# A change to a kernel

A Trainium2 kernel in raw Bass. Each change is traced through the code before it is run; then its result is given, and at the end why.

## The inputs

From the reference program:

~~~python
D_MODEL = 2048
BATCH = 1
SEQ = 256
DEPTH = 1
N_BRANCHES = 3
POOL_WINDOWS = (2, 4, 8, 16)
N_POOL_GROUPS = 4
POOL_DIM = D_MODEL // 2
POOL_GROUP_DIM = POOL_DIM // N_POOL_GROUPS
CONV_DIM = D_MODEL // 2
CONV_WIDTH = 3
N_HEADS = 8
HEAD_DIM = 128
N_KV_HEADS = 2
GROUP = N_HEADS // N_KV_HEADS
ATTN_DIM = N_HEADS * HEAD_DIM
IDX_HEADS = 16
IDX_DIM = 64
TOPK_MAX = 256
Q_BLOCK = 128
NUM_BUCKETS = 32
MAX_EXACT = NUM_BUCKETS // 2
MAX_DISTANCE = 128
BRANCH_DIM = D_MODEL // 2
MLP_HIDDEN = 4 * D_MODEL
NORM_EPS = 1e-6
IN_SPLITS = (POOL_DIM, CONV_DIM, CONV_DIM, CONV_DIM, ATTN_DIM, N_KV_HEADS * HEAD_DIM,
             N_KV_HEADS * HEAD_DIM, IDX_HEADS * IDX_DIM, IDX_DIM, IDX_HEADS)
IN_WIDTH = sum(IN_SPLITS)
CTX_LEN = 256
GRID_W = 64
ATT_W = (3 * D_MODEL) // 4
N_Q_HEADS = ATT_W // HEAD_DIM
N_KV_HEADS_2 = 4
Q_PER_KV = N_Q_HEADS // N_KV_HEADS_2
KV_W = N_KV_HEADS_2 * HEAD_DIM
FNET_W = D_MODEL // 4
N_FNET_GROUPS = 4
FNET_GROUP = FNET_W // N_FNET_GROUPS
def setup_inputs(seed=0):
    out = dict(first_inputs(seed))
    for name, value in second_inputs(seed + 1).items():
        if name != "x":
            out[name + "_2"] = value
    return out
def setup_inputs(seed=0):
    import zlib
    import numpy as np
    out = dict(_drawn_inputs(seed))
    spreads = {}
    factors = {'ctx_2': 5.758,
     'b_ada_2': 8.0,
     'norm_g_2': 8.0,
     'q_norm_g_2': 8.0,
     'k_norm_g_2': 8.0,
     'final_g_2': 5.563}
    for name, (base, spread) in spreads.items():
        noise = np.random.default_rng([zlib.crc32(name.encode()), seed]).standard_normal(out[name].shape)
        drawn = base * np.exp(spread * noise) if base else spread * noise
        out[name] = __import__('jax').numpy.asarray(drawn.astype(out[name].dtype))
    for name, factor in factors.items():
        out[name] = (out[name] * factor).astype(out[name].dtype)
    return out
~~~

## The kernel

This version passes the check below. Parts that the changes do not touch are left out, as marked.

~~~python
import math
from contextlib import ExitStack
import numpy as np
import concourse.bass as bass
from concourse import mybir
from concourse.alu_op_type import AluOpType as ALU
ACT = mybir.ActivationFunctionType
AX = mybir.AxisListType.X
F32 = mybir.dt.float32
F32R = mybir.dt.float32r
D = 2048
# ... lines 12 to 18 stand in the diff
BIG = 1e30
PE, AC, DV, PO, SP = "pe", "act", "dve", "pool", "sp"
def constants():
    t = np.arange(256)
    pm = np.zeros((256, 4, 256), np.float64)
    for g, w in enumerate((2, 4, 8, 16)):
        for i in t:
            lo = max(i + 1 - w, 0)
            pm[lo:i + 1, g, i] = 1.0 / (i + 1 - lo)
            pm[i, g, i] -= 1.0
    pm = pm.reshape(2, 128, 4 * 256).transpose(1, 0, 2).reshape(128, 2048)
    onehot = np.zeros((32, 384), np.float32)
    for j in range(384):
        d = 255 - j
        if d >= 0:
            b = d if d < 16 else min(16 + int(math.log(d / 16) / math.log(8) * 16), 31)
# ... lines 35 to 38 left out
    ang = np.stack([(t // 64).astype(np.float32)[:, None] * inv, (t % 64).astype(np.float32)[:, None] * inv], 1)
    co, si = np.cos(ang.astype(np.float64)), np.sin(ang.astype(np.float64))
    rc = np.tile(np.stack([co, co], 2).reshape(256, 128), (1, 4))
    rs = np.tile(np.stack([-si, si], 2).reshape(256, 128), (1, 4))
    rc = rc.reshape(2, 128, 512).transpose(1, 0, 2).reshape(128, 1024)
    rs = rs.reshape(2, 128, 512).transpose(1, 0, 2).reshape(128, 1024)
    a = 2 * np.pi * (np.outer(t, t) % 256) / 256
    cs = np.concatenate([np.cos(a), np.sin(a)], 1).reshape(2, 128, 512).transpose(1, 0, 2).reshape(128, 1024)
    d = np.arange(128)
    b = 2 * np.pi * (np.outer(d, d) % 128) / 128
    cd = np.concatenate([np.cos(b), -np.sin(b)], 1) / math.sqrt(256 * 128)
    s5 = np.zeros((5, 130), np.float32)
    s5[:, 0] = (1, 0, 1, 0, 1)
    s5[:, 1] = (0, 1, 0, 1, 1)
    s5[:, 2:] = s5[:, 0:1]
    f = {"k_ident": np.eye(128), "k_flip": np.eye(128)[::-1], "k_pm": pm, "k_onehot": onehot, "k_cm": cm, "k_rc": rc, "k_rs": rs,
# ... lines 55 to 60 stand in the diff
        self.q = {e: [] for e in (PE, AC, DV, PO, SP)}
        self.seen = {e: {} for e in self.q}
        self.count = {}
        self.sems = {}
        for e in (PE, AC, DV, PO):
            self.new_sem(e)
    def new_sem(self, name):
        self.sems[name] = self.ctx.enter_context(self.nc.semaphore("s_" + name))
        self.count[name] = 0
        return name
    def wait(self, eng, *tokens):
        for t in tokens:
            if t is None:
                continue
            if isinstance(t, list):
# ... lines 76 to 82 left out
    def op(self, eng, fn, *tokens):
        self.wait(eng, *tokens)
        self.count[eng] += 1
        s = self.sems[eng]
        self.q[eng].append(lambda e: fn(e).then_inc(s, 1))
        return (eng, self.count[eng])
# ... lines 89 to 97 left out
class Pool:
    def __init__(self, bufs):
        self.free = [(b, []) for b in bufs]
    def put(self, b, *tokens):
        self.free.append((b, list(tokens)))
# ... lines 103 to 105 left out
        self.read = None
        self.ready = {}
class Job:
    def __init__(self, mode, op, w, kt0, nkt, cols, epilogue, need=(), gate=None):
        self.mode, self.op, self.w, self.kt0, self.nkt, self.cols = mode, op, w, kt0, nkt, cols
        self.epilogue, self.need = epilogue, need
        self.n = sum(c[1] for c in cols)
        self.banks = None
def program(nc, a, out, scratch_e, scratch_x):
    ctx = ExitStack()
    with ctx:
        ctx.enter_context(nc.allow_low_precision("float32 values are kept in two exact float32r parts"))
        p = Program(nc, ctx)
        base = nc.sbuf_base
        top = [(base + 63) // 64 * 64]
        def at(name, shape, off, dt=F32):
            return nc.alloc_sbuf_tensor_at(name, shape, dt, offset=off)
        def sb(name, shape, dt=F32):
            size = 4 * int(np.prod(shape[1:]))
            t = at(name, shape, top[0], dt)
            top[0] += (size + 31) // 32 * 32
            return t
        raw = [sb(f"raw{i}", [128, KC, 512]) for i in range(NRAW)]
        whi = [sb(f"whi{i}", [128, KC, 512], F32R) for i in range(NSPL)]
        wlo = [sb(f"wlo{i}", [128, KC, 512], F32R) for i in range(NSPL)]
        op0_at = top[0]
# ... lines 132 to 138 stand in the diff
        c4 = sb("c4", [128, 188], F32R)
        csil = sb("csil", [128, 32])
        abt = sb("abt", [128, 32, 2])
        acol = sb("acol", [128, 16, 2])
        a5 = sb("a5", [128, 512])
        s5 = sb("s5", [128, 130])
        gqk = sb("gqk", [128, 2, 128])
        mhalf = sb("mhalf", [128, 4])
        stat = sb("stat", [128, 420])
        ss_all = sb("ss_all", [128, 3, 2, 4])
        big = top[0]
        assert big + 72 * 1024 <= nc.sbuf_usable_end, (big, nc.sbuf_usable_end)
        def bg(name, shape, kb, dt=F32):
            return at(name, shape, big + int(kb * 1024), dt)
        qb = bg("qb", [128, 8, 256], 0)
# ... lines 154 to 157 left out
        bt = bg("bt", [128, 8, 256], 14)
# ... lines 159 to 161 left out
        mk = bg("mk", [128, 2, 256], 26)
# ... lines 163 to 186 left out
        zs = bg("zs", [128, 16, 256], 8)
        qt = bg("qt", [128, 12, 256], 24)
        ktx = bg("ktx", [128, 4, 256], 36)
        vx = bg("vx", [128, 2, 512], 40)
        rct = bg("rct", [128, 2, 512], 44)
        rst = bg("rst", [128, 2, 512], 48)
        ub = bg("ub", [128, 2, 512], 52)
        cst = bg("cst", [128, 2, 512], 56)
        cdt = bg("cdt", [128, 2, 128], 60)
        MG = Operand(bg("mgh", [128, 16, 256], 24, F32R), bg("mgl", [128, 16, 256], 40, F32R))
        ga = [bg(f"ga{i}", [128, 4, 256], 56 + 4 * i) for i in range(2)]
        gb = [bg(f"gb{i}", [128, 4, 256], 64 + 4 * i) for i in range(2)]
        gbc = bg("gbc", [128, 2048], 0)
        X2 = bg("X2", [128, 2, 2048], 8)
        fgb = at("fgb", [128, 2048], op1_at)
# ... lines 202 to 210 stand in the diff
        statn = [0]
        def load(name, dst, src, *tokens, eng=PO):
            R[name] = p.dma(eng, p.new_sem("d_" + name), dst, src, *tokens)
            return R[name]
        def col(n=2):
            i = statn[0]
            statn[0] += n
            assert statn[0] <= 420
            return stat[:, i:i + n]
        def dbg(name, ap, *toks):
            if DBG is not None:
                d = nc.dram_tensor("dbg_" + name, list(ap.shape), F32, kind="ExternalOutput").ap()
                p.dma(SP, p.new_sem("dbg_" + name), d, ap, *toks)
                DBG.append("dbg_" + name)
        def step():
            for t in list(tasks):
                if t[1] > 0:
                    t[1] -= 1
                    continue
                try:
                    n = next(t[0])
                    t[1] = (n or 1) - 1
                except StopIteration:
                    tasks.remove(t)
        def until(cond, what=""):
            n = 0
            while not cond():
# ... lines 238 to 243 stand in the diff
                n = next(gen)
                t[1] = (n or 1) - 1
                tasks.append(t)
            except StopIteration:
                pass
        def take(pool):
            while not pool.free:
                yield 1
            return pool.free.pop(0)
        def have(*names):
            while not all(n in R for n in names):
                yield 1
        def split(src, tok, hi, lo, *war, fast=False):
            if fast:
                t = p.op(DV, lambda e: e.tensor_copy(hi, src), tok, *war)
# ... lines 259 to 261 left out
        def rstd(dst, ss, tok, n=D):
            t = p.op(DV, lambda e: e.tensor_scalar(dst, ss, 1.0 / n, EPS, ALU.mult, ALU.add), tok)
            k = dst.shape[-1]
            return p.op(PO, lambda e: e.tensor_tensor(dst, dst, mhalf[:, 0:k], ALU.pow), t, R["mhalf"])
        def norm_rows(src, dst, junk, tok, *war):
            done = []
            sq = None
            for tt in range(2):
# ... lines 270 to 274 left out
                done.append(p.op(DV, lambda e, tt=tt, s=s: e.tensor_scalar(dst[:, tt, :], src[:, tt, :], s[:, 1:2], None, ALU.mult), t, *war))
            return done
        def to_operand(src, toks, a_of, b_of, op, *war, last=None):
            for kp in range(8):
                ps, fr = yield from take(misc)
# ... lines 280 to 287 left out
                tm, ftm = yield from take(tmp)
# ... lines 289 to 294 left out
                misc.put(ps, u)
                src2 = tm[:, :].rearrange("p (k t) -> p k t", k=2)
                z = split(src2, u, op.hi[:, 2 * kp:2 * kp + 2, :], op.lo[:, 2 * kp:2 * kp + 2, :], op.read, *war, fast=True)
                tmp.put(tm, z)
# ... lines 299 to 321 left out
        def setup():
            ps, fr = yield from take(misc)
# ... lines 324 to 327 left out
            misc.put(ps, R["vat"])
            z = p.op(DV, lambda e: e.memset(c4[:, :].bitcast(F32), 0.0))
            t = p.op(AC, lambda e: e.activation(csil[:, :], vbt[:, CC0:CC0 + 32], ACT.Sigmoid), R["vbt"])
            t = p.op(DV, lambda e: e.tensor_tensor(csil[:, :], csil[:, :], vbt[:, CC0:CC0 + 32], ALU.mult), t)
            cv = c4[:, 0:64].rearrange("p (k f) -> p f k", f=4)
            sv = csil[:, :].rearrange("p (f k) -> p f k", f=2)
            t = p.op(DV, lambda e: e.tensor_copy(cv[:, 0:2, :], sv), t, z)
            R["c4"] = p.op(DV, lambda e: e.tensor_tensor(cv[:, 2:4, :], sv, cv[:, 0:2, :].bitcast(F32), ALU.subtract), t)
            yield 3
            xn = yield from norm_rows(x0, x0, junk0[:, :], [R["x0"]] * 2)
            yield from to_operand(x0, xn, lambda kt: vat[:, kt:kt + 1], None, OP0, R["vat"], last="x0T")
        def done(job, *tokens):
            main.put(job.banks, *tokens)
        def ada(j):
            def run(job, t):
                b = job.banks
                if j >= 8:
                    yield from have("attn2")
# ... lines 346 to 352 stand in the diff
                    for m in range(4):
                        f = lambda e, m=m, ps=ps: e.matmul(ps[:, 2 * m:2 * m + 2], a5[0:5, 128 * m:128 * m + 128], s5[0:5, 0:2], start=True, stop=True)
                        t = p.op(PE, f, fr, u, tb, R["s5"])
                    v = p.op(DV, lambda e: e.tensor_copy(abt[:, 4 * j:4 * j + 4, :], ps[:, 0:8].rearrange("p (m f) -> p m f", m=4)), t)
                else:
                    t = p.op(PE, lambda e: e.matmul(ps[:, :], s5[0:5, 2:130], a5[0:5, :], start=True, stop=True), fr, u, tb, R["s5"])
                    o = gbc[:, 512 * (j - 8):512 * (j - 7)]
                    v = p.op(DV, lambda e: e.tensor_copy(o, ps[:, :]), t, R["attn2"])
                rows.put(0, t)
                R[f"ada{j}"] = v
                misc.put(ps, v)
                if j == 7:
                    n = vbt[:, NG0:NG0 + 16]
                    for f in range(2):
                        v = p.op(DV, lambda e, f=f: e.scalar_tensor_tensor(acol[:, :, f], abt[:, 16:32, f], 1.0, n, ALU.add, ALU.mult), v, R["vbt"])
                    R["acol"] = v
            return run
        def ev_copy(dst, name, *war):
            def run(job, t):
                nm = job.n // 128
                out_t = []
                for b in range((nm + 1) // 2):
                    k = min(2, nm - 2 * b)
                    o = dst[:, 2 * b:2 * b + k, :]
                    s = job.banks[b][:, 0:256 * k].rearrange("p (k t) -> p k t", k=k)
# ... lines 378 to 387 left out
        def ep_kk(job, t):
            b0, b1 = job.banks
# ... lines 390 to 395 left out
        def ep_vw(job, t):
            o = []
            for tt in range(2):
                b = job.banks[tt]
                o.append(p.op(AC, lambda e, b=b, tt=tt: e.activation(v1[:, tt, :], b[:, 0:256], ACT.Copy), t))
                o.append(p.op(DV, lambda e, b=b, tt=tt: e.tensor_scalar(wi[:, tt, :], b[:, 256:272], 0.25, None, ALU.mult), o[-1]))
# ... lines 402 to 406 left out
        def indexer():
            yield from have("qi0", "qi1", "k1", "v1", "cm")
# ... lines 409 to 411 left out
            for tt, par, i in units:
                nh, nk = (2, 256) if tt else (4, 128)
                hs = [par + 2 * (nh * i + j) for j in range(nh)]
                ps, fr = yield from take(misc)
                for j, h in enumerate(hs):
# ... lines 417 to 422 left out
                tm, ftm = yield from take(tmp)
                u = p.op(AC, lambda e, tm=tm, ps=ps: e.activation(tm[:, :], ps[:, :], ACT.Relu), t, ftm)
                misc.put(ps, u)
                for j, h in enumerate(hs):
                    s, r, w = sc[:, tt, 0:nk], tm[:, j * nk:(j + 1) * nk], wi[:, tt, h:h + 1]
                    if first[tt]:
                        first[tt] = False
                        v = p.op(DV, lambda e, s=s, r=r, w=w: e.tensor_scalar(s, r, w, None, ALU.mult), u, R["v1"])
                    else:
                        v = p.op(DV, lambda e, s=s, r=r, w=w: e.scalar_tensor_tensor(s, r, w, s, ALU.mult, ALU.add), u, last[tt])
                    last[tt] = v
                tmp.put(tm, v)
# ... lines 435 to 437 left out
            for tt in range(2):
                nk = 128 * (tt + 1)
                s, w, m = sc[:, tt, 0:nk], wk[:, tt, 0:nk], mk[:, tt, 0:nk]
# ... lines 441 to 449 left out
                v = p.op(DV, lambda e, s=s, m=m: e.tensor_scalar(m, s, -2e38, BIG, ALU.is_le, ALU.mult), v)
                v = p.op(DV, lambda e, c=c, m=m: e.scalar_tensor_tensor(m, m, -BIG, c, ALU.add, ALU.add), v)
            R["mk"] = v
        def bias_table():
# ... lines 454 to 456 left out
            ps, fr = yield from take(misc)
            t = p.op(PE, lambda e: e.matmul(ps[0:8, 0:384], a5[0:32, 0:8], oneh[0:32, :], start=True, stop=True), fr, rb, R["oneh"])
            rows.put(0, t)
            v = p.op(DV, lambda e: e.tensor_copy(erow[0:8, :], ps[0:8, 0:384]), t)
            misc.put(ps, v)
# ... lines 462 to 464 left out
        def pool_ep(j):
            def run(job, t):
                o = []
                for tt in range(2):
                    b = job.banks[tt]
                    o.append(p.op(AC, lambda e, b=b, tt=tt: e.activation(pu[:, tt, :], b[:, :], ACT.Copy), t, R.get("pu_free"), R["x0T"]))
                done(job, o)
                yield 1
                for g in range(2):
                    gg = 2 * j + g
                    ps, fr = yield from take(misc)
                    for ct in range(2):
                        for st in range(2):
                            f = lambda e, ct=ct, st=st, g=g, gg=gg, ps=ps: e.matmul(
                                ps[:, ct * 256:ct * 256 + 256], pu[:, st, g * 256 + ct * 128:g * 256 + ct * 128 + 128],
                                pm[:, st, gg, :], start=(st == 0), stop=(st == 1))
# ... lines 481 to 483 left out
                    tm, ftm = yield from take(tmp)
                    v = p.op(AC, lambda e, tm=tm, ps=ps: e.activation(tm[:, :], ps[:, :], ACT.Copy), u, ftm)
                    misc.put(ps, v)
                    yield 1
                    ps, fr = yield from take(misc)
# ... lines 489 to 495 left out
                    tn, ftn = yield from take(tmp)
# ... lines 497 to 500 left out
                    misc.put(ps, w)
                    tmp.put(tm, u)
                    z = split(tn[:, :].rearrange("p (k t) -> p k t", k=2), w, OP1.hi[:, 2 * gg:2 * gg + 2, :], OP1.lo[:, 2 * gg:2 * gg + 2, :])
                    tmp.put(tn, z)
# ... lines 505 to 508 left out
        def conv_u(job, t):
            o = []
            for b in range(2):
                s = job.banks[b][:, :].rearrange("p (k t) -> p k t", k=2)
# ... lines 513 to 517 left out
        def conv_c(blk):
            def run(job, t):
# ... lines 520 to 522 left out
                for b in range(2):
                    s = job.banks[b][:, :].rearrange("p (k t) -> p k t", k=2)
                    o.append(p.op(DV, lambda e, b=b, s=s: e.tensor_tensor(cz[:, 2 * b:2 * b + 2, 2:258], s, cu[:, 2 * b:2 * b + 2, :], ALU.mult), t, R["cu"], R.get("cz_free")))
                done(job, o)
                yield 1
                for c in range(4):
                    ct = 4 * blk + c
                    w = lambda k, ct=ct: vbt[:, CW0 + 8 * k + ct:CW0 + 8 * k + ct + 1]
                    v = p.op(DV, lambda e, c=c, w=w: e.tensor_scalar(cu[:, c, :], cz[:, c, 0:256], w(0), None, ALU.mult), o, R["cz0"], R["vbt"])
                    for k in (1, 2):
                        v = p.op(DV, lambda e, c=c, w=w, k=k: e.scalar_tensor_tensor(cu[:, c, :], cz[:, c, k:k + 256], w(k), cu[:, c, :], ALU.mult, ALU.add), v)
# ... lines 534 to 537 left out
        def conv_b(blk):
            def run(job, t):
                yield from have(f"cy{blk}")
                o = []
                for b in range(2):
                    tm, ftm = yield from take(tmp)
                    s = job.banks[b][:, :].rearrange("p (k t) -> p k t", k=2)
                    d = tm[:, :].rearrange("p (k t) -> p k t", k=2)
                    u = p.op(DV, lambda e, b=b, s=s, d=d: e.tensor_tensor(d, s, cu[:, 2 * b:2 * b + 2, :], ALU.mult), t, R[f"cy{blk}"], ftm)
# ... lines 547 to 549 left out
                    tmp.put(tm, z)
# ... lines 551 to 554 left out
        def dbg1():
            yield from have("x0T")
            dbg("hh", OP0.hi[:, :, :].bitcast(F32), R["x0T"], OP0.ready[15])
            dbg("vat", vat[:, :], R["vat"])
            dbg("vbt", vbt[:, :], R["vbt"])
            yield from have("qi0", "qi1")
            dbg("qi", qb[:, :, :], R["qi0"], R["qi1"])
            yield from have("v1")
            dbg("kt1", kt1[:, :, :], R["k1"]); dbg("kid", kid[:, :], R["k1"])
            dbg("v1", v1[:, :, :], R["v1"]); dbg("wi", wi[:, :, :], R["v1"])
            yield from have("mk")
            dbg("sc", mk[:, 1, :], R["mk"])
            yield from have("pool3", "cu_free", "q1", "q0")
            dbg("q", qb[:, :, :], R["q0"], R["q1"])
            dbg("yp", OP1.hi[:, :, :].bitcast(F32), OP1.ready[15], OP1.ready[7])
            yield from have("bt")
            dbg("bt", bt[:, :, :], R["bt"])
            yield from have("attn1")
# ... lines 573 to 579 stand in the diff
            for i in range(4):
                tm, ftm = yield from take(tmp)
                load(f"bt{i}", tm[:, :].rearrange("p (h s) -> p h s", h=2), bass.AP(scratch_e.tensor, 768 * i, [[1, 128], [384, 2], [1, 256]]), R["erow_w"], ftm)
                ps, fr = yield from take(misc)
                t = p.op(PE, lambda e, ps=ps, tm=tm: e.matmul(ps[:, :], flip[:, :], tm[:, :], start=True, stop=True), fr, R["flip"], R[f"bt{i}"])
                tmp.put(tm, t)
                v = p.op(AC, lambda e, ps=ps, i=i: e.activation(bt[:, 2 * i:2 * i + 2, :], ps[:, :].rearrange("p (h s) -> p h s", h=2), ACT.Copy), t, R["pool3"])
                misc.put(ps, v)
# ... lines 588 to 595 stand in the diff
                    o = (0, 128, 384)
                    nk = 128 * (tt + 1)
                    f = lambda e, tt=tt, nk=nk, ps=ps, g=g, h=h, o=o: e.matmul(
                        ps[:, o[tt]:o[tt + 1]], qb[:, h, tt * 128:tt * 128 + 128], kt1[:, g, 0:nk], start=True, stop=True)
                    t = p.op(PE, f, fr, R["q0"], R["q1"], R["k1"])
                yield 1
                tm, ftm = yield from take(tmp)
                st = col(8)
                r0 = []
                for tt in range(2):
                    nk = 128 * (tt + 1)
                    L = tm[:, o[tt]:o[tt + 1]]
                    bb = bt[:, h, 128 * (1 - tt):256]
                    v = p.op(DV, lambda e, L=L, bb=bb, ps=ps, tt=tt, o=o: e.scalar_tensor_tensor(
                        L, ps[:, o[tt]:o[tt + 1]], ATT_SCALE, bb, ALU.mult, ALU.add), t, ftm, R["bt"])
                    r0.append(v)
                misc.put(ps, r0)
                for tt in range(2):
                    nk = 128 * (tt + 1)
                    L = tm[:, o[tt]:o[tt + 1]]
                    v = p.op(DV, lambda e, L=L, tt=tt, nk=nk, st=st: e.tensor_tensor_reduce(
                        L, L, mk[:, tt, 0:nk], 1.0, -3e38, ALU.add, ALU.max, st[:, tt:tt + 1]), r0, R["mk"])
                v = p.op(DV, lambda e, st=st: e.tensor_scalar(st[:, 2:4], st[:, 0:2], -1.0, None, ALU.mult), v)
                for tt in range(2):
# ... lines 620 to 631 stand in the diff
                    t = p.op(PE, f, fr, w)
                yield 1
                tn, ftn = yield from take(tmp)
# ... lines 635 to 641 stand in the diff
                f = lambda e, ps=ps, tn=tn, g=g: e.matmul(ps[:, 128:256], v1[:, 1, g * 128:g * 128 + 128], tn[:, 256:384], start=False, stop=True)
                t = p.op(PE, f)
                tmp.put(tn, t)
                yield 1
                z = split(ps[:, 0:256], t, YA.hi[:, h, :], YA.lo[:, h, :], R["x0T"])
# ... lines 647 to 653 stand in the diff
                g = gt[(4 * n + c) % 2]
                fr = R.get(f"gtfree{(4 * n + c) % 2}")
                for m in range(4):
                    k = 64 + 16 * n + 4 * c + m
                    u = p.op(AC, lambda e, m=m, k=k: e.activation(
                        g[:, m, :], job.banks[m // 2][:, 256 * (m % 2):256 * (m % 2) + 256], ACT.Sigmoid, bias=vat[:, k:k + 1]),
                        t, R["vat"], fr, R["cy1"])
                gate_tok[n, c] = u
                done(job, u)
                return
                yield
            return run
        def branch_ep(n, c):
            def run(job, t):
                i = (4 * n + c) % 2
                g = gt[i]
                o = []
                for b in range(2):
                    s = job.banks[b][:, :].rearrange("p (k t) -> p k t", k=2)
                    m = mx[:, 4 * c + 2 * b:4 * c + 2 * b + 2, :]
                    gg = g[:, 2 * b:2 * b + 2, :]
                    if n == 0:
                        u = p.op(DV, lambda e, s=s, m=m, gg=gg: e.tensor_tensor(m, s, gg, ALU.mult), t, gate_tok[n, c], R["cu_free"], R["pool3"])
                        o.append(u)
                        continue
                    u = p.op(DV, lambda e, s=s, gg=gg: e.tensor_tensor(gg, s, gg, ALU.mult), t, gate_tok[n, c])
# ... lines 680 to 693 left out
        def wout_ep(c):
            def run(job, t):
# ... lines 696 to 699 left out
                for tt in range(2):
                    tm, ftm = yield from take(tmp)
                    b = job.banks[tt]
                    u = p.op(AC, lambda e, b=b, tt=tt, tm=tm: e.activation(tm[:, :], b[:, :], ACT.Square, accum_out=ss[:, tt, c:c + 1]), t, ftm)
                    tmp.put(tm, u)
                    v = p.op(DV, lambda e, b=b, tt=tt: e.tensor_tensor(macc[:, tt, 512 * c:512 * c + 512], b[:, :], g1b[:, 512 * c:512 * c + 512], ALU.mult), u, R["g1b"])
# ... lines 706 to 711 left out
        def after_mix():
            ss = ss_t[0]
            xs = []
            for tt in range(2):
# ... lines 716 to 719 left out
                xs.append(p.op(DV, lambda e, tt=tt, s=s: e.scalar_tensor_tensor(
                    X[:, tt, :], macc[:, tt, :], s[:, 1:2], X[:, tt, :], ALU.mult, ALU.add), t, R["xr"]))
# ... lines 722 to 724 left out
            yield from have("acol")
# ... lines 726 to 729 left out
        def up_ep(blk, c):
            def run(job, t):
                for b in range(2):
                    tm, ftm = yield from take(tmp)
                    k = 4 * c + 2 * b
                    bk = job.banks[b]
# ... lines 736 to 738 left out
                    v = p.op(DV, lambda e, tm=tm: e.tensor_tensor(tm[:, :], tm[:, :], tm[:, :], ALU.mult), u)
                    z = split(tm[:, :].rearrange("p (k t) -> p k t", k=2), v, OP1.hi[:, k:k + 2, :], OP1.lo[:, k:k + 2, :], OP1.read)
                    tmp.put(tm, z)
# ... lines 742 to 744 left out
        def down_ep(blk, c):
            def run(job, t):
                o = []
                for tt in range(2):
                    b = job.banks[tt]
                    m = macc[:, tt, 512 * c:512 * c + 512]
                    if blk == 0:
                        yield from have("ctxT")
# ... lines 753 to 756 left out
                    if blk == 3:
                        tm, ftm = yield from take(tmp)
                        v = p.op(AC, lambda e, m=m, tt=tt, tm=tm: e.activation(tm[:, :], m, ACT.Square, accum_out=ss_t[1][:, tt, c:c + 1]), u, ftm)
                        tmp.put(tm, v)
# ... lines 761 to 766 left out
        def after_mlp(o):
# ... lines 768 to 776 left out
            for tt in range(2):
                s, t = ts[tt]
                t = p.op(DV, lambda e, tt=tt, s=s: e.scalar_tensor_tensor(
                    macc[:, tt, :], macc[:, tt, :], s[:, 1:2], g3b[:, :], ALU.mult, ALU.mult), t, R["g3b"], R["mlp0"], R["mlp1"], R["mlp2"])
# ... lines 781 to 787 left out
        def qk_ep(kind, j):
            def run(job, t):
                g = gqk[:, 0 if kind == "q" else 1, :]
                rope = kind != "kc"
                dst = {"q": qt, "k": ktx, "kc": ktc}[kind]
                fin, outs = [], []
                for tt in range(2):
                    b = job.banks[tt]
                    t1, f1 = yield from take(tmp)
                    s = col(8)
                    u = p.op(AC, lambda e, b=b, t1=t1: e.activation(t1[:, :], b[:, :], ACT.Square), t, f1)
                    v = p.op(DV, lambda e, t1=t1, s=s: e.tensor_reduce(s[:, 0:4], t1[:, :].rearrange("p (h d) -> p h d", h=4), AX, ALU.add), u)
                    v = rstd(s[:, 4:8], s[:, 0:4], v, 128)
                    for h in range(4):
                        w = p.op(DV, lambda e, h=h, b=b, t1=t1, s=s: e.scalar_tensor_tensor(
                            t1[:, 128 * h:128 * h + 128], b[:, 128 * h:128 * h + 128], s[:, 4 + h:5 + h], g, ALU.mult, ALU.mult), v, R["gq"], R["gk"])
                    fin.append(w)
                    if rope:
                        t2, f2 = yield from take(tmp)
                        sv = t1[:, :].rearrange("p (a h f) -> p a h f", h=2, f=32)
                        dv = t2[:, :].rearrange("p (a h f) -> p a h f", h=2, f=32)
                        rv = rst[:, tt, :].rearrange("p (a h f) -> p a h f", h=2, f=32)
                        y1 = p.op(DV, lambda e, sv=sv, dv=dv, rv=rv: e.tensor_tensor(dv[:, :, 0, :], sv[:, :, 1, :], rv[:, :, 0, :], ALU.mult), w, f2, R["rope"])
                        y2 = p.op(DV, lambda e, sv=sv, dv=dv, rv=rv: e.tensor_tensor(dv[:, :, 1, :], sv[:, :, 0, :], rv[:, :, 1, :], ALU.mult), w)
                        y3 = p.op(DV, lambda e, t1=t1, tt=tt: e.tensor_tensor(t1[:, :], t1[:, :], rct[:, tt, :], ALU.mult), y1, y2)
                        w = p.op(DV, lambda e, t1=t1, t2=t2: e.tensor_tensor(t1[:, :], t1[:, :], t2[:, :], ALU.add), y3)
# ... lines 814 to 820 stand in the diff
                    for h in range(4):
                        f = lambda e, h=h, ps=ps, t1=t1: e.transpose(ps[:, 128 * h:128 * h + 128], t1[:, 128 * h:128 * h + 128], ident[:, :])
                        u = p.op(PE, f, fr, w)
                    tmp.put(t1, u)
                    h0 = 4 * j
                    v = p.op(AC, lambda e, ps=ps, tt=tt, h0=h0: e.activation(
                        dst[:, h0:h0 + 4, 128 * tt:128 * tt + 128], ps[:, :].rearrange("p (h t) -> p h t", h=4), ACT.Copy), u, R.get("x2T"), R["branches"])
                    misc.put(ps, v)
                    R[f"{kind}t{j}"] = v
                    yield 1
            return run
        def v_ep(dst, name, *war):
            def run(job, t):
                o = []
                for tt in range(2):
                    b = job.banks[tt]
                    o.append(p.op(AC, lambda e, b=b, tt=tt: e.activation(dst[:, tt, :], b[:, :], ACT.Copy), t, [R[w] for w in war]))
                R[name] = o
                done(job, o)
                return
                yield
            return run
        def silu_ep(k0, name):
            def run(job, t):
                o = []
                for b in range(2):
                    s = job.banks[b][:, :].rearrange("p (k t) -> p k t", k=2)
                    d = zs[:, k0 + 2 * b:k0 + 2 * b + 2, :]
                    u = p.op(AC, lambda e, s=s, d=d: e.activation(d, s, ACT.Sigmoid), t, R["xw"], R["x2n"])
                    o.append(p.op(DV, lambda e, s=s, d=d: e.tensor_tensor(d, s, d, ALU.mult), u))
# ... lines 851 to 855 left out
        def fourier():
            yield from have("ub", "zb")
            for g in range(4):
                ps, fr = yield from take(misc)
# ... lines 860 to 863 left out
                tm, ftm = yield from take(tmp)
                u = p.op(AC, lambda e, ps=ps, tm=tm: e.activation(tm[:, :], ps[:, :], ACT.Copy), t, ftm)
                misc.put(ps, u)
                yield 1
                ps, fr = yield from take(misc)
                for i in range(2):
                    f = lambda e, i=i, ps=ps, tm=tm: e.matmul(ps[:, 0:256], cdt[:, i, :], tm[:, 256 * i:256 * i + 256], start=(i == 0), stop=(i == 1))
                    t = p.op(PE, f, fr, u)
                tmp.put(tm, t)
                yield 1
                tm, ftm = yield from take(tmp)
                v = p.op(DV, lambda e, ps=ps, tm=tm, g=g: e.tensor_tensor(tm[:, 0:256], ps[:, 0:256], zs[:, 12 + g, :], ALU.mult), t, ftm, R["zb"])
                misc.put(ps, v)
                z = split(tm[:, 0:256], v, OP1.hi[:, 12 + g, :], OP1.lo[:, 12 + g, :], OP1.read, R["x2n"])
                tmp.put(tm, z)
                OP1.ready[12 + g] = z
                yield 1
            R["fourier"] = [z, t]
        def attn2(hs):
            yield from have("kt0", "vx", "kct0", "vc")
# ... lines 884 to 897 stand in the diff
                    tm, ftm = yield from take(tmp)
# ... lines 899 to 915 stand in the diff
                    for st_ in range(4):
                        vv = vx if st_ < 2 else vc
                        f = lambda e, st_=st_, tt=tt, tm=tm, vv=vv, ps=ps, kv=kv: e.matmul(
                            ps[:, 128 * tt:128 * tt + 128], vv[:, st_ % 2, 128 * kv:128 * kv + 128], tm[:, 128 * st_:128 * st_ + 128],
                            start=(st_ == 0), stop=(st_ == 3))
                        t = p.op(PE, f, fr, u, R["vx"], R["vc"])
                    tmp.put(tm, t)
                yield from have(f"za{h // 4}")
                yield 1
                tm, ftm = yield from take(tmp)
                v = p.op(DV, lambda e, ps=ps, tm=tm, h=h: e.tensor_tensor(tm[:, 0:256], ps[:, 0:256], zs[:, h, :], ALU.mult), t, ftm, R[f"za{h // 4}"])
                misc.put(ps, v)
                z = split(tm[:, 0:256], v, OP1.hi[:, h, :], OP1.lo[:, h, :], OP1.read, R["x2n"])
                tmp.put(tm, z)
                OP1.ready[h] = z
            R[f"attn2{hs[0] % 2}"] = [t, z]
        def after_attn2():
            yield from have("attn20", "attn21", "fourier")
# ... lines 934 to 936 left out
        def gate2_ep(buf, c, name):
            def run(job, t):
                yield from have("fourier")
                for m in range(4):
                    u = p.op(AC, lambda e, m=m: e.activation(
                        buf[c % 2][:, m, :], job.banks[m // 2][:, 256 * (m % 2):256 * (m % 2) + 256], ACT.Sigmoid),
                        t, R.get(f"{name}free{c % 2}"), R["fourier"], R["x2n"])
# ... lines 944 to 948 left out
        def pb_wait(c):
            def run(j, t):
                yield from have(f"gb{c}")
                o = []
                for b in range(2):
                    s = j.banks[b][:, :].rearrange("p (k t) -> p k t", k=2)
                    g = gb[c % 2][:, 2 * b:2 * b + 2, :]
                    o.append(p.op(DV, lambda e, s=s, g=g: e.tensor_tensor(g, s, g, ALU.mult), t, R[f"gb{c}"]))
# ... lines 957 to 959 left out
        def pa_wait(c):
            def run(j, t):
                yield from have(f"ga{c}", f"pb{c}", "attn2")
                o = []
                for b in range(2):
                    s = j.banks[b][:, :].rearrange("p (k t) -> p k t", k=2)
                    g = ga[c % 2][:, 2 * b:2 * b + 2, :]
                    m = gb[c % 2][:, 2 * b:2 * b + 2, :]
                    u = p.op(DV, lambda e, s=s, g=g: e.tensor_tensor(g, s, g, ALU.mult), t, R[f"ga{c}"])
# ... lines 969 to 976 left out
        def out2_ep(c):
            def run(job, t):
# ... lines 979 to 981 left out
                for tt in range(2):
                    tm, ftm = yield from take(tmp)
                    b = job.banks[tt]
                    u = p.op(DV, lambda e, b=b, tm=tm: e.tensor_tensor(tm[:, :], b[:, :], gbc[:, 512 * c:512 * c + 512], ALU.mult), t, ftm, R[f"ada{8 + c}"])
# ... lines 986 to 988 left out
                    tmp.put(tm, w)
                    R["ss2"] = w
                done(job, o)
                if c == 3:
                    outs = []
                    for tt in range(2):
# ... lines 995 to 997 left out
                        for hf in range(2):
                            sl = slice(1024 * hf, 1024 * hf + 1024)
                            t2 = p.op(DV, lambda e, tt=tt, s=s, sl=sl: e.scalar_tensor_tensor(
                                X2[:, tt, sl], X2[:, tt, sl], s[:, 1:2], fgb[:, sl], ALU.mult, ALU.mult), t, R["fgb"])
# ... lines 1002 to 1009 left out
        def J(mode, op, w, cols, ep, nkt=16, kt0=0, wk0=0, need=()):
            wv = w.rearrange("(k p) n -> p k n", p=128)[:, wk0:wk0 + nkt, :]
            return Job(mode, op, wv, kt0, nkt, cols, ep, need)
        C4 = Operand(c4, c4)
        def A(j):
            return J("ada", C4, a["w_ada_2"][0], [(512 * j, 512)], ada(j), need=("c4",))
# ... lines 1016 to 1035 left out
        ph1 = [
            W(OP0, w_in, 5632, ev_copy(qb, "qi0", "x0T")),
# ... lines 1038 to 1046 left out
        ph1 += [W(OP0, w_in, 4096, ev_copy(qb, "q0", "qi_done")), W(OP0, w_in, 4608, ev_copy(qb[:, 4:8, :], "q1", "qi_done"))]
# ... lines 1048 to 1085 left out
        def late_loads():
            yield from have("x0T")
            load("pw", pw[:, :, :, :], a["pool_w"].rearrange("l g (c p) d -> p (l g) c d", p=128), R["x0T"])
            yield from have("branches")
            w = [R["branches"], R["attn1"]]
            load("xr", X[:, :, :], a["x"].rearrange("b (t p) n -> p (b t) n", p=128), *w)
            load("g1b", g1b[:, :], a["norm_gains"][0, 1:2, :].partition_broadcast(128).rearrange("p a n -> p (a n)"), *w)
            yield from have("vc")
            while HCjobs_read() is None:
                yield 1
            w = [HC.read]
            R["rope1"] = load("rope_c", rct[:, :, :], a["k_rc"].rearrange("p (t n) -> p t n", t=2), *w)
            R["rope2"] = load("rope_s", rst[:, :, :], a["k_rs"].rearrange("p (t n) -> p t n", t=2), *w)
            R["rope"] = [R["rope1"], R["rope2"]]
            f1 = load("cs", cst[:, :, :], a["k_cs"].rearrange("p (t n) -> p t n", t=2), *w)
            f2 = load("cd", cdt[:, :, :], a["k_cd"].rearrange("p (t n) -> p t n", t=2), *w)
            R["fft"] = [f1, f2]
            start(attn2(range(0, 12, 2)))
            start(attn2(range(1, 12, 2)))
            start(after_attn2())
            start(fourier())
        def HCjobs_read():
            return HC.read if R.get("vc") else None
# ... lines 1109 to 1115 stand in the diff
        state = {"dma": 0, "split": 0}
        def emit_dma(i):
            job, k, nk = seq[i]
            w = [lo_tok[i - NRAW]] if i >= NRAW else []
            sl = i % NRAW
            o = 0
            for c0, cn in job.cols:
                t = p.dma(SP, raw_sem[sl], raw[sl][:, 0:nk, o:o + cn], job.w[:, k:k + nk, c0:c0 + cn], *w)
                o += cn
            return t
        dma_tok = {}
        def emit_split(i):
            job, k, nk = seq[i]
            w = [pe_tok[i - NSPL]] if i >= NSPL else []
            r, h, l = raw[i % NRAW], whi[i % NSPL], wlo[i % NSPL]
            r, h, l = (x[:, 0:nk, 0:job.n] for x in (r, h, l))
            t = p.op(AC, lambda e: e.activation(h, r, ACT.Copy), dma_tok[i], *w)
            lo_tok[i] = p.op(DV, lambda e: e.tensor_tensor(l, r, h.bitcast(F32), ALU.subtract), t, dma_tok[i], *w)
# ... lines 1134 to 1141 stand in the diff
                job.wait0 = [job.fr] + [R[x] for x in job.need]
            op = job.op
            if job.mode != "ada":
                for kk in range(k, k + nk):
                    until(lambda: job.kt0 + kk in op.ready, ("operand", i, kk))
                job.wait0 += [op.ready[job.kt0 + kk] for kk in range(k, k + nk)]
            w = job.wait0 + [lo_tok[i]]
            h, l = whi[i % NSPL], wlo[i % NSPL]
            last = None
            mms = []
            for kk in range(nk):
                kg = k + kk
                ka = job.kt0 + kg
                end = kg == job.nkt - 1
                if job.mode == "ada":
                    for m, ww in enumerate((h, l)):
                        mms.append((job.banks[:, :], op.hi[:, 4 * ka:4 * ka + 128], ww[:, kk, 0:512], kg == 0 and m == 0, end and m == 1))
                elif job.mode == "T":
                    for tt in range(2):
                        xh, xl = (x[:, ka, 128 * tt:128 * tt + 128] for x in (op.hi, op.lo))
                        o = job.banks[tt][:, 0:job.n]
# ... lines 1163 to 1165 left out
                else:
                    for m in range(job.n // 128):
                        o = job.banks[m // 2][:, 256 * (m % 2):256 * (m % 2) + 256]
# ... lines 1169 to 1184 left out
        for i in range(-AHEAD, n):
            j = i + AHEAD
            for d in range(state["dma"], min(n, j + NRAW)):
                if d < NRAW or d - NRAW in lo_tok:
# ... lines 1189 to 1225 left out
def kernel(**inputs):
# ... lines 1227 to 1232 left out
    for name, v in given.items():
        arrays[f"in_{name}"] = v
        aps[name] = nc.dram_tensor(f"in_{name}", v.shape, mybir.dt.from_np(v.dtype), kind="ExternalInput").ap()
    out = nc.dram_tensor("out_dram", (1, 256, D), F32, kind="ExternalOutput").ap()
# ... lines 1237 to 1241 left out
~~~

## The check

Each version is built for the chip and then run in the instruction-level simulator with its race detector on. The run must end, and the outputs must be finite and agree with the reference within bounds. A version can fail by a data race, a semaphore race, a deadlock, NaN or inf, wrong values, a read of memory that it has not written, or a refusal by the build. The simulator fills memory that was never written with NaN and refuses most reads of bytes that still belong to an earlier tile. The race detector takes semaphore waits and drains, with what follows from them, as order. Queue order serves between TensorE's matmuls and transposes, except in the row-tile case below; on another engine it does not order a compute instruction's write after an earlier compute instruction's read, whatever the distance. It also counts as data races, when nothing orders them, two engines on one PSUM bank and 32-partition quadrant, reads included; two matmuls from different row tiles of one tiling mode into one bank and quadrant; and two Pool instructions in which different Q7 cores both read or both write the same 16 partitions, the cores being counted from each operand's start partition. A wait on an engine's compute instruction covers its earlier compute instructions. Most reads of SBUF or PSUM bytes last written under another tensor's name are refused, padding included.

## Change 1, to the kernel above

~~~diff
--- before.py
+++ after.py
@@ -12,7 +12,7 @@
 EPS = 1e-6
 HID = 8192
 KC = 2
-NRAW = 6
+NRAW = 5
 NSPL = 4
 AHEAD = 3
 ATT_SCALE = 128 ** -0.5
@@ -55,6 +55,7 @@
          "k_cs": cs, "k_cd": cd, "k_s5": s5}
     return {n: np.ascontiguousarray(v, dtype=np.float32) for n, v in f.items()}
 DBG = None
+UN = []
 class Program:
     def __init__(self, nc, ctx):
         self.nc, self.ctx = nc, ctx
@@ -132,7 +133,7 @@
         OP0 = Operand(sb("op0h", [128, 16, 256], F32R), sb("op0l", [128, 16, 256], F32R))
         op1_at = top[0]
         OP1 = Operand(sb("op1h", [128, 16, 256], F32R), sb("op1l", [128, 16, 256], F32R))
-        tmp = Pool([sb(f"tmp{i}", [128, 512]) for i in range(4)])
+        tmp = Pool([sb(f"tmp{i}", [128, 512]) for i in range(6)])
         ident = sb("ident", [128, 128])
         vat = sb("vat", [128, 112])
         vbt = sb("vbt", [128, 82])
@@ -202,9 +203,8 @@
         junk2 = at("junk2", [128, 2048], op1_at + 8192)
         bank = [ctx.enter_context(nc.psum_tensor(f"ps{i}", [128, 512], F32)) for i in range(8)]
         main = Pool([(bank[0], bank[1]), (bank[2], bank[3])])
-        side = Pool([bank[4]])
         rows = Pool([0])
-        misc = Pool([bank[5], bank[6], bank[7]])
+        misc = Pool([bank[4], bank[5], bank[6], bank[7]])
         raw_sem = [p.new_sem(f"raw{i}") for i in range(NRAW)]
         R = {}
         tasks = []
@@ -238,6 +238,7 @@
                 step()
                 n += 1
                 assert n < 500, ("never ready", what)
+            if n: UN.append((n, what))
         def start(gen):
             t = [gen, 0]
             try:
@@ -346,7 +347,7 @@
                 _, fa = yield from take(rows)
                 tb = p.dma(PO, "d_a5", a5[4:5, :], a["b_ada_2"][0:1, 512 * j:512 * j + 512], fa)
                 u = p.op(DV, lambda e: e.tensor_copy(a5[0:4, :], b[0:4, :]), t, fa)
-                side.put(b, u)
+                misc.put(b, u)
                 yield 1
                 ps, fr = yield from take(misc)
                 if j < 8:
@@ -573,7 +574,7 @@
             dbg("ya", YA.hi[:, :, :].bitcast(F32), R["attn1"])
             yield from have("branches")
             dbg("ms", mx[:, :, :], R["branches"], R["mx3"])
-        def attn1():
+        def attn1_table():
             yield from have("pool3", "erow_w")
             load("flip", flip[:, :], a["k_flip"], R["erow_m"])
             bts = []
@@ -588,8 +589,9 @@
                 bts.append(v)
                 yield 2
             R["bt"] = bts
-            yield from have("mk", "q1", "q0", "x0T")
-            for h in range(8):
+        def attn1(hs):
+            yield from have("mk", "q1", "q0", "x0T", "bt")
+            for h in hs:
                 ps, fr = yield from take(misc)
                 g = h // 4
                 for tt in range(2):
@@ -620,12 +622,11 @@
                     L = tm[:, o[tt]:o[tt + 1]]
                     u = p.op(AC, lambda e, L=L, tt=tt, st=st: e.activation(
                         L, L, ACT.Exp, bias=st[:, 2 + tt:3 + tt], accum_out=st[:, 4 + tt:5 + tt]), v)
-                yield 1
                 v = p.op(DV, lambda e, st=st: e.reciprocal(st[:, 6:8], st[:, 4:6]), u)
                 for tt in range(2):
                     L = tm[:, o[tt]:o[tt + 1]]
                     w = p.op(DV, lambda e, L=L, tt=tt, st=st: e.tensor_scalar(L, L, st[:, 6 + tt:7 + tt], None, ALU.mult), v, u)
-                yield 1
+                yield 2
                 ps, fr = yield from take(misc)
                 for i in range(3):
                     f = lambda e, i=i, ps=ps, tm=tm: e.transpose(ps[:, i * 128:i * 128 + 128], tm[:, (0, 128, 256)[i]:(0, 128, 256)[i] + 128], ident[:, :])
@@ -635,7 +636,7 @@
                 u = p.op(AC, lambda e, ps=ps, tn=tn: e.activation(tn[:, 0:384], ps[:, 0:384], ACT.Copy), t, ftn)
                 misc.put(ps, u)
                 tmp.put(tm, t)
-                yield 1
+                yield 2
                 ps, fr = yield from take(misc)
                 f = lambda e, ps=ps, tn=tn, g=g: e.matmul(ps[:, 0:256], v1[:, 0, g * 128:g * 128 + 128], tn[:, 0:256], start=True, stop=False)
                 p.quiet(PE, f, fr, u, R["v1"])
@@ -647,7 +648,9 @@
                 misc.put(ps, z)
                 YA.ready[h] = z
                 yield 1
-            R["attn1"] = z
+            R[f"attn1{hs[0]}"] = z
+            if "attn10" in R and "attn11" in R:
+                R["attn1"] = [R["attn10"], R["attn11"]]
         gate_tok = {}
         def gate_ep(n, c):
             def run(job, t):
@@ -814,7 +817,7 @@
                         tmp.put(t2, w)
                     outs.append((t1, w))
                 done(job, fin)
-                yield 1
+                yield 3
                 for tt in range(2):
                     t1, w = outs[tt]
                     ps, fr = yield from take(misc)
@@ -884,14 +887,17 @@
             for h in hs:
                 yield from have(f"qt{h // 4}")
                 kv = h // 3
-                pts = []
+                sc2 = []
                 for tt in range(2):
                     ps, fr = yield from take(misc)
                     for i, kk in enumerate((ktx, ktc)):
                         f = lambda e, i=i, kk=kk, ps=ps, tt=tt, h=h, kv=kv: e.matmul(
                             ps[:, 256 * i:256 * i + 256], qt[:, h, 128 * tt:128 * tt + 128], kk[:, kv, :], start=True, stop=True)
                         t = p.op(PE, f, fr, R[f"qt{h // 4}"], R["kt0"], R["kct0"])
-                    yield 1
+                    sc2.append((ps, t))
+                yield 1
+                prob = []
+                for ps, t in sc2:
                     st = col(4)
                     v = p.op(DV, lambda e, ps=ps, st=st: e.tensor_reduce(st[:, 0:1], ps[:, :], AX, ALU.max), t)
                     v = p.op(DV, lambda e, st=st: e.tensor_scalar(st[:, 1:2], st[:, 0:1], -ATT_SCALE, None, ALU.mult), v)
@@ -899,17 +905,26 @@
                     u = p.op(AC, lambda e, ps=ps, st=st, tm=tm: e.activation(
                         tm[:, :], ps[:, :], ACT.Exp, bias=st[:, 1:2], scale=ATT_SCALE, accum_out=st[:, 2:3]), v, ftm)
                     misc.put(ps, u)
-                    yield 1
+                    prob.append((tm, st, u))
+                ws = []
+                for tm, st, u in prob:
                     v = p.op(DV, lambda e, st=st: e.reciprocal(st[:, 3:4], st[:, 2:3]), u)
-                    w = p.op(DV, lambda e, st=st, tm=tm: e.tensor_scalar(tm[:, :], tm[:, :], st[:, 3:4], None, ALU.mult), v)
+                    ws.append(p.op(DV, lambda e, st=st, tm=tm: e.tensor_scalar(tm[:, :], tm[:, :], st[:, 3:4], None, ALU.mult), v))
+                yield 2
+                tr = []
+                for (tm, st, u), w in zip(prob, ws):
                     ps, fr = yield from take(misc)
                     for i in range(4):
                         f = lambda e, i=i, ps=ps, tm=tm: e.transpose(ps[:, 128 * i:128 * i + 128], tm[:, 128 * i:128 * i + 128], ident[:, :])
                         t = p.op(PE, f, fr, w)
-                    yield 1
+                    tr.append((ps, tm, t))
+                yield 1
+                pts = []
+                for ps, tm, t in tr:
                     u = p.op(AC, lambda e, ps=ps, tm=tm: e.activation(tm[:, :], ps[:, :], ACT.Copy), t)
                     misc.put(ps, u)
                     pts.append((tm, u))
+                yield 2
                 ps, fr = yield from take(misc)
                 for tt in range(2):
                     tm, u = pts[tt]
@@ -1109,7 +1124,9 @@
         if DBG is not None:
             start(dbg1())
         start(late_loads())
-        start(attn1())
+        start(attn1_table())
+        start(attn1(range(0, 8, 2)))
+        start(attn1(range(1, 8, 2)))
         junk4 = bg("junk4", [128, 2048], 40)
         n = len(seq)
         lo_tok, pe_tok = {}, {}
@@ -1134,8 +1151,8 @@
         def emit_pe(i):
             job, k, nk = seq[i]
             if job.banks is None:
-                pool = side if job.mode == "ada" else main
-                until(lambda: pool.free, "banks")
+                pool = misc if job.mode == "ada" else main
+                until(lambda: pool.free, ("banks", i))
                 job.banks, job.fr = pool.free.pop(0)
                 for x in job.need:
                     until(lambda: x in R, x)
~~~

### Trace

1. Hunks in order.
 - `NRAW` 6 to 5: staging buffers `raw0..4`, five `raw_sem`.
 - `UN = []`: a Python list.
 - `tmp`: 4 to 6 buffers of [128, 512] fp32.
 - `side` goes; `misc` holds banks 4, 5, 6, 7.
 - `until` appends to `UN`.
 - `ada` returns its bank with `misc.put(b, u)`.
 - `attn1` becomes `attn1_table()` plus `attn1(hs)`, which also waits for "bt"; its yields move.
 - `R["attn1"]` becomes a list of two tokens.
 - `qk_ep`: `yield 1` becomes `yield 3`.
 - `attn2`: both row halves are carried together, in `sc2`, `prob`, `tr`, `pts`.
 - Three tasks start in place of `attn1()`.
 - `emit_pe`: ada jobs take from `misc`.

2. Space. One `raw` is 2*512*4 = 4096 bytes per partition. Two `tmp` add 2*2048 = 4096. Everything after `tmp`, `big` included, keeps its address, so the assert on `big + 72 * 1024` sees the same number.

3. Does the five-deep ring stay ordered? Item 0 loads `raw[0]`, and item 5 reloads it with `w = [lo_tok[0]]`. That DVE subtract reads `raw[0]` and itself waits for the ACT copy `t`, so both readers are finished. A middle item, 12, uses slot 2 and waits `lo_tok[7]`, also slot 2. Semaphore and buffer share the index `i % NRAW`. The issue loop has `if d < NRAW or d - NRAW in lo_tok`, so the dictionary is never read too early. `NSPL` and `AHEAD` do not move, so `pe_tok[i - NSPL]` keeps its meaning.

4. Bank 4 shared: can an ada accumulation meet another user? `job.banks, job.fr = pool.free.pop(0)` removes the bank from `misc.free` for the whole job. `job.fr` enters `wait0`, which is in `w = job.wait0 + [lo_tok[i]]`. The bank returns after `u`, the DVE copy of rows 0 to 3, which waits for the job's `t`. A later taker receives `u` as `fr`. Its matmuls start with `start=True` in a bank held alone, and other groups run in other banks, so no accumulation bits are cleared under it; the Trainium skill's PSUM page ties that clearing to a bank and quadrant.

5. Can ada now starve `misc`? For j < 8 the epilogue takes `rows`, copies, returns `b`, and only then takes a second bank while holding `rows`. A second ada job could hold a bank and wait for `rows`, but a job has 16/2 = 8 chunks, and an epilogue needs few steps, so bank holders remain few. For j >= 8 the bank is held through `yield from have("attn2")`. Previously the single `side` bank stopped a second such job; now up to four could take banks. That would block `attn2` if A(8) to A(11) were all emitted ahead of its end. Their places in `seq` are left out. With one or two held, two or three banks remain for the attention tasks. This is a build-time risk: `assert n < 500` would trip.

6. Late binding: `op` stores `fn` and calls it later, so loop variables must be bound. In the new `attn2`, the reduce binds `ps=ps, st=st`; the Exp binds `ps`, `st`, `tm`; the reciprocal binds `st`; the scale binds `st`, `tm`; transpose and copy bind `ps`, `tm`. The score lambda binds `i`, `kk`, `ps`, `tt`, `h`, `kv`. In `attn1` the shared `o` is bound as `o=o`, and `g`, `h` likewise. Nothing picks up a later value.

7. `attn2` order for h = 0. Scores: two banks, each with its own final PE token. Per half: max reads the bank after `t`; negation waits for it; Exp waits `v` and `ftm`, and its `u` frees the bank. The max is covered through `v`. Reciprocal waits `u`, the scale waits the reciprocal, transposes wait `fr, w`, and the ACT copy into the same `tm` waits `t`, so PE has read all of `tm` and the DVE write preceded it. `zip(prob, ws)` pairs halves correctly. PV reads with `pts[tt]` and its `u`, then `tmp.put(tm, t)`. For h = 10 the tokens have the same form.

8. Two `attn1` tasks. Heads 0, 2, 4, 6 and 1, 3, 5, 7 write separate `YA` planes and separate `col(8)` columns; `bt`, `mk`, `qb`, `kt1`, `v1` are only read. Does PV break when interleaved? The quiet matmul and the `start=False` one have no yield between them, and each task has its own bank. The removed yield took no wait away: the reciprocal still waits `u`, the last Exp, which covers the earlier one.

9. `R["attn1"]`: `hs[0]` is 0 or 1, giving "attn10" and "attn11"; the second to end sets the list. Each entry is a DVE split that waits for that task's last PV on PE, so earlier heads are covered too. Nested lists reach `wait`, which has an `isinstance(t, list)` branch; its body is left out, yet the list `R["branches"]` inside `[R[w] for w in war]` already nests.

10. Does `bt` keep its guard? `attn1_table` writes it after `R["pool3"]`, sets `R["bt"] = bts`, and the heads wait both by `have` and by the token `R["bt"]`.

11. Hold-and-wait while building. An `attn1` task holds at most one bank and two `tmp`: four `tmp` of six for the pair, two banks of four. That leaves room. In `attn2` a task may hold two banks wanting `tmp`, or two `tmp` plus one bank wanting a second bank. Two tasks at the same stage need four banks, exactly the pool, or four `tmp`. `fourier` holds one bank or one `tmp`; `qk_ep` holds two `t1`, briefly three buffers. A full cycle would need one task with two banks, the other with one, `fourier` with one, and two `qk_ep` epilogues holding four `tmp`. Successive q jobs are at least eight chunks apart, while an epilogue's fixed yields are about five, so two at once are unlikely. If no cycle forms, every token names an already emitted instruction, so device queues cannot wait in a circle.

12. Weighing. Memory order, bindings and space all close. The riskiest new access is an ada accumulation in a bank from `misc`, closed by `job.wait0 = [job.fr] + ...` and `misc.put(b, u)`. What remains is a builder stall from banks held over `have("attn2")` or the pool cycle of step 11; neither follows from the printed lines. A pass is forecast, with a deadlock found in the build as the leading alternative.

Verdict before the run: it passes the check (chance of passing: 82 in 100).

### Result

The version read memory that it had not written, or went out of bounds.

~~~text
RuntimeError: Attempt to read data for sbuf tensor qt_123 (id: 80) accessed memory that's potentially conflicting with
  - macc_115 (line 123, 
~~~

## Trying a fix

The message, cut after `(line 123, `, says a read of `qt` met bytes still belonging to `macc`: that part of `qt` had not been written. `qk_ep` fills `qt` in two `tt` halves, but runs `R[f"{kind}t{j}"] = v` inside the loop, so the name exists after `tt` 0, and `yield 1` follows. `attn2` passes `have(f"qt{h // 4}")` in that gap. Before, its own `yield 1` separated the two score halves; the `sc2` hunk removed it, so columns 128:256 of `qt` can be read by PE before the second ACT copy is emitted, with only the first copy's token. A repair can publish the name after both halves. Doing so in `qk_ep` also covers `kt0` and `kct0`, whose scores read all 256 columns, and keeps the paired `attn2`.

~~~diff
--- before.py
+++ after.py
@@ -830,5 +830,6 @@
                         dst[:, h0:h0 + 4, 128 * tt:128 * tt + 128], ps[:, :].rearrange("p (h t) -> p h t", h=4), ACT.Copy), u, R.get("x2T"), R["branches"])
                     misc.put(ps, v)
-                    R[f"{kind}t{j}"] = v
+                    if tt == 1:
+                        R[f"{kind}t{j}"] = v
                     yield 1
             return run
~~~

Each name now appears only when both halves are emitted, and its token is the second ACT copy, which covers the first. No score matmul can then precede either write. The failing version was built to the end, so no pool stall showed; starting `attn2` later shifts who holds the four `misc` banks and six `tmp`, though a task waiting for `qt` at the top of its loop holds neither. A stall or a second early read is the remaining risk; a pass is more likely. Chance of passing: 85 in 100.

The patched version passed the check.

The pass confirms that publishing the name after both halves removes the refused read. The patch cures the fault. It gives up only the emission of first-half scores before the second `qt` half; the paired `attn2` stays. `v_ep` already sets `R[name]` after its loop. No run tested the other hunks alone, the changed `attn1` among them, and the patched version was not run on a chip.

## Why change 1 failed

The rule, taken from the code, is that where a name in `R` is a reader's only guard, the writes of all the bytes that it reads must have been emitted when the name appears, and its token must cover them. In the passing kernel the `tt` = 0 scores were followed by `yield 1` and more, so the second half was emitted in time and the token, looked up again, was the newer one. That was pacing, not a guard.

A chip would be harmed (not run): the second half's transposes sit behind these matmuls on the PE queue, where the Trainium skill's PSUM page says matmuls run in program order, so old bytes are read.

The trace in hindsight. Step 7 went wrong. It listed "Scores: two banks, each with its own final PE token" and followed the banks, `tmp` and `st`, but never asked who writes the matmul's operand `qt[:, h, 128 * tt:128 * tt + 128]` before the read. It took `have(f"qt{h // 4}")` to mean the whole of `qt`; reading the end of `qk_ep` beside the moved `yield 1` would have shown otherwise.

Step 11 counted `qk_ep` yields only for pool occupancy. Its closing remark that every token names an emitted instruction is about deadlock; a token can be emitted and still cover half of the bytes. What it says a full cycle "would need" is also too narrow: with two ada jobs holding banks over `have("attn2")`, as in step 5, two `attn2` tasks that each hold one bank and want a second would stall with no `qk_ep` epilogue in the cycle. Whether such jobs come that early stands in left-out lines, and the runs showed no stall. Step 12's "Memory order, bindings and space all close" is therefore false, and its leading alternative, a deadlock in the build, was not what happened.

To carry over. When a change moves or removes a yield ahead of a read in a generator-scheduled kernel, find where the ready name is set: a name published inside the writer's loop vouches only for the parts already emitted.
